# A change to a kernel

A Trainium2 kernel in Tile. Each change is traced through the code before it is run; then its result is given, and at the end why.

## The inputs

From the reference program:

~~~python
D_MODEL = 1024
BATCH = 1
SEQ = 256
DEPTH = 1
MEM_LEN = 256
HEAD_DIM = 64
N_HEADS = D_MODEL // HEAD_DIM
N_KV_GROUPS = 4
HEADS_PER_GROUP = N_HEADS // N_KV_GROUPS
CMP_BLOCK = 32
CMP_STRIDE = 16
SEL_BLOCK = 64
SEL_TOP_N = 16
WINDOW = 512
Q_BLOCK = 128
SEL_Q_CHUNK = 16
CONV_CH = D_MODEL
CONV_WIDTH = 31
X_HEADS = 4
X_HEAD_DIM = D_MODEL // X_HEADS
D_FF = int(math.ceil(8 * D_MODEL / 3 / 256)) * 256
REL_BUCKETS = 32
REL_MAX_DIST = 128
EPS = 1e-6
SPLIT_SIZES = (
    2 * CONV_CH,
    N_HEADS * HEAD_DIM,
    N_KV_GROUPS * HEAD_DIM,
    N_KV_GROUPS * HEAD_DIM,
    N_KV_GROUPS * HEAD_DIM,
    N_KV_GROUPS * HEAD_DIM,
    N_KV_GROUPS * HEAD_DIM,
    N_KV_GROUPS * HEAD_DIM,
    3 * N_HEADS,
    D_MODEL,
    D_MODEL,
)
N_IN = sum(SPLIT_SIZES)
SPLIT_POINTS = tuple(int(v) for v in np.cumsum(SPLIT_SIZES)[:-1])
D_MIX = D_MODEL
D_A = D_MIX // 2
D_B = D_MIX - D_A
A_GROUPS = 8
A_GROUP_DIM = D_A // A_GROUPS
CHUNK = 128
B_HEADS = 8
N_KEYS = 128
def setup_inputs(seed=0):
    out = dict(first_inputs(seed))
    for name, value in second_inputs(seed + 1).items():
        if name != "x":
            out[name + "_2"] = value
    return out
def setup_inputs(seed=0):
    import zlib
    import numpy as np
    out = dict(_drawn_inputs(seed))
    spreads = {}
    factors = {'norm_mix_g': 3.104,
     'conv_ln_g': 2.726,
     'norm_x_g': 6.649,
     'ln_v_g_2': 10.55,
     'ln_v_b_2': 9.861,
     'b_spatial_2': 10.412,
     'out_norm_a_g_2': 10.774,
     'out_norm_b_g_2': 10.305,
     'norm2_g_2': 9.936,
     'final_norm_g_2': 8.178,
     'conv_dw_b': 3.234,
     'conv_ln_b': 4.726,
     'norm_ffn_g': 4.305}
    for name, (base, spread) in spreads.items():
        noise = np.random.default_rng([zlib.crc32(name.encode()), seed]).standard_normal(out[name].shape)
        drawn = base * np.exp(spread * noise) if base else spread * noise
        out[name] = __import__('jax').numpy.asarray(drawn.astype(out[name].dtype))
    for name, factor in factors.items():
        out[name] = (out[name] * factor).astype(out[name].dtype)
    return out
~~~

## The kernel

This version passes the check below. Parts that the changes do not touch are left out, as marked.

~~~python
import math
from collections import deque
from contextlib import ExitStack
import numpy as np
import concourse.bass as bass
import concourse.tile as tile
from concourse import mybir
from concourse._compat import with_exitstack
from concourse.masks import make_identity
F32 = mybir.dt.float32
F32R = mybir.dt.float32r
U32 = mybir.dt.uint32
BF16 = mybir.dt.bfloat16
ACTF = mybir.ActivationFunctionType
# ... lines 15 to 17 left out
P = 128
S = 256
D = 1024
KK = D // P
DFF = 2816
EPS = 1e-6
NEG = -1e30
CW = 31
N_CMP = 15
N_EXP = 16384
CF = 2048
class Stream:
    def __init__(self, nc, raws, pairs, chunks, plain):
        self.nc, self.free, self.pairs, self.chunks, self.plain = nc, list(raws), pairs, chunks, plain
        self.n_loaded = self.n_split = self.n_used = 0
        self.raw, self.parts, self.late = deque(), deque(), []
        self.ahead = len(pairs) - 1
        self.kept = self.retired = None
    def load(self):
        while self.free and self.n_loaded < len(self.chunks):
            src = self.chunks[self.n_loaded][1]
            buf = self.free.pop(0)
            n = src.shape[1]
            self.nc.sync.dma_start(out=buf[:, 0:n], in_=src)
            self.raw.append((buf, n))
            self.n_loaded += 1
    def release(self, buf):
        if buf is self.retired:
            self.retired = None
        else:
            self.free.append(buf)
# ... lines 49 to 54 left out
    def split(self, upto):
        while self.n_split < min(upto, len(self.chunks)):
            self.load()
            buf, n = self.raw.popleft()
            raw = buf[:, 0:n]
            if self.chunks[self.n_split][0] in self.plain:
                self.parts.append(raw)
                self.kept = buf
            else:
                pair = self.pairs.pop(0)
                self.pairs.append(pair)
                hi, lo = (t[:, 0:n] for t in pair)
                self.nc.scalar.copy(out=hi, in_=raw)
                self.nc.vector.tensor_tensor(out=lo, in0=raw, in1=hi.bitcast(F32), op=ALU.subtract)
                self.parts.append((hi, lo))
                self.release(buf)
                self.load()
            self.n_split += 1
    def give_back(self):
        self.release(self.kept)
        self.load()
    def add_pair(self, pair):
        self.pairs.insert(0, pair)
        self.ahead += 1
    def drop_pair(self, pair):
        self.pairs = [p for p in self.pairs if p is not pair]
        self.ahead -= 1
    def flush(self):
        late, self.late = self.late, []
        for f in late:
            f()
    def defer(self, f):
        self.late.append(f)
    def next(self, name, ahead=None):
        assert self.chunks[self.n_used][0] == name, (self.chunks[self.n_used][0], name)
        self.split(self.n_used + 1 + (self.ahead if ahead is None else ahead))
        self.n_used += 1
        self.flush()
        return self.parts.popleft()
def drive(g):
    return next(g, "end") != "end"
@with_exitstack
def tile_model(ctx: ExitStack, tc: tile.TileContext, I: dict, out: bass.AP, dbg=None):
    nc = tc.nc
    V, A, T = nc.vector, nc.scalar, nc.tensor
    ctx.enter_context(tc.manual_schedule())
    bg = deque()
    def run_bg(budget):
        while bg and budget > 0:
            cost, f = bg.popleft()
            f()
            budget -= cost
# ... lines 107 to 112 left out
    const = ctx.enter_context(tc.tile_pool(name="const", bufs=1))
    xnt_p = ctx.enter_context(tc.tile_pool(name="xnt", bufs=1))
# ... lines 115 to 118 left out
    def listed(*names):
        for nm in names:
            if isinstance(nm, tuple):
                nm, at = nm
                chunks.append((nm, I[nm][at]))
            elif len(I[nm].shape) == 2:
# ... lines 125 to 135 stand in the diff
    raws = fixed(const, 3, F32, "raw")
    dense = ctx.enter_context(ExitStack())
    par = dense.enter_context(tc.tile_pool(name="par", bufs=1))
    st = Stream(nc, raws, list(zip(his, los)), chunks, ("mem", "cmp_w1"))
    def mm_tile():
        return ps_mm.tile([P, 512], F32, tag="mm", name="mm")
    def tp_tile():
        return ps_tp.tile([P, 512], F32, tag="tp", name="tp")
    ident = const.tile([P, P], F32, name="ident")
    make_identity(nc, ident)
    expo = const.tile([P, 2], F32, name="expo")
    nc.gpsimd.memset(expo, -0.5)
    x_dram = tc.dram_tile([P, 2, D], F32, name="x_dram")
    def split3(hi, lo, src):
        A.copy(out=hi, in_=src)
        V.tensor_tensor(out=lo, in0=src, in1=hi.bitcast(F32), op=ALU.subtract)
# ... lines 152 to 173 left out
    def cols2(name, ah, al, evac, ahead=None):
        w = st.next(name, ahead)
        ps = mm_tile()
        form2(ps[:, 0:S], w, ah, al, 0)
        yield
        form2(ps[:, S:2 * S], w, ah, al, 1)
        st.defer(lambda: evac(ps))
        yield
    def cols1(name, ah, al, evac):
        pp = [mm_tile(), mm_tile()]
        for c in range(2):
            w = st.next(name)
            for tt in range(2):
                form1(pp[tt], w, ah, al, 4 * c, 4, tt, 0, 512, c == 0, c == 1)
                if c == 1:
                    st.defer(lambda tt=tt: evac(tt, pp[tt]))
                yield
# ... lines 191 to 197 stand in the diff
            for tt in range(2):
                for hf in range(2):
                    form1(pp[tt][hf], w, ah, al, 2 * c, 2, tt, hf * 512, 512, c == 0, False)
        c = n_chunks - 2
        w0 = st.next(name)
        w1 = st.next(name, 0)
        for tt in range(2):
            for hf in range(2):
# ... lines 206 to 220 stand in the diff
    def rms_scale(pool, dst, src, width, gain):
        junk = pool.tile([P, D], BF16, tag="junk", bufs=1, name="junk")
        ss = pool.tile([P, 1], F32, tag="ss", name="ss")
        A.activation(out=junk[:, 0:width], in_=src, func=ACTF.Square, accum_out=ss)
        rstd_of(ss, ss, 1.0 / width, 1)
        V.scalar_tensor_tensor(out=dst, in0=src, scalar=ss, in1=gain, op0=ALU.mult, op1=ALU.mult)
    def transpose_split(src, hh, hl, tt, by=None):
        for c in range(0, KK, 4):
            ps = tp_tile()
            for k in range(4):
                o, i = ps[:, k * P:(k + 1) * P], src[:, (c + k) * P:(c + k + 1) * P]
                if by is None:
                    T.transpose(out=o, in_=i, identity=ident)
                else:
                    T.matmul(out=o, lhsT=i, rhs=by, start=True, stop=True)
            pv = ps.rearrange("p (k t) -> p k t", k=4)
            a = hh[:, c:c + 4, tt * P:(tt + 1) * P]
            b = hl[:, c:c + 4, tt * P:(tt + 1) * P]
            A.copy(out=a, in_=pv)
            V.tensor_tensor(out=b, in0=pv, in1=a.bitcast(F32), op=ALU.subtract)
    res = dense.enter_context(tc.tile_pool(name="res", bufs=1))
    ht_p = dense.enter_context(tc.tile_pool(name="ht", bufs=1))
    wk = dense.enter_context(tc.tile_pool(name="wk", bufs=2))
    def x_tile():
# ... lines 245 to 251 stand in the diff
        return t
    def new_ht():
        hh = ht_p.tile([P, KK, S], F32R, tag="hh", name="hh")
# ... lines 255 to 261 stand in the diff
            c = slice(hf * 512, (hf + 1) * 512)
# ... lines 263 to 283 stand in the diff
    cbias = m1.tile([P, 2, 16, 16], F32, name="cbias")
# ... lines 285 to 301 stand in the diff
    brev = []
    for n, tag in enumerate(("cacc", "qT")):
# ... lines 304 to 309 stand in the diff
    for n, nm in enumerate(("conv_dw_b", "conv_ln_g", "conv_ln_b")):
        nc.gpsimd.dma_start(out=cvec[:, n, :], in_=I[nm])
    cm0 = m1.tile([P, 16], F32, name="cm0")
# ... lines 313 to 316 left out
    nc.gpsimd.dma_start(out=cpos, in_=I["cmp_pos"])
    cw2 = m1.tile([64, 2, 64], F32, name="cw2")
    nc.gpsimd.dma_start(out=cw2, in_=I["cmp_w2"])
# ... lines 320 to 357 stand in the diff
    def conv_tap(j, w):
        V.scalar_tensor_tensor(out=cacc[:, j, :], in0=vpad[:, j, w:w + S], scalar=dww[:, j, w:w + 1],
# ... lines 360 to 366 stand in the diff
                for w in range(CW):
                    for i in (j - 1, j):
                        bg.append((0.4, (lambda i=i: conv_first(i)) if w == 0 else (lambda i=i, w=w: conv_tap(i, w))))
# ... lines 370 to 375 stand in the diff
    nsa = res.tile([P, 2, D], F32, tag="x", name="nsa")
    nsah = nsa.rearrange("p t (h d) -> p t h d", h=16)
    zkv = m1.tile([P, 2, 4, S], F32, tag="ynew", name="zkv")
# ... lines 379 to 385 stand in the diff
                nc.gpsimd.dma_start(out=zkv[0:64, n, g, :], in_=src)
                nc.gpsimd.dma_start(out=zkv[64:P, n, g, 0:S - 1], in_=src[:, 1:S])
        return evac
    for n in range(2):
        all_of(cols2("w_c", hh, hl, z_evac(n)), 1.2)
    qT = m1.tile([P, 8, S], F32, tag="qT", name="qT")
# ... lines 392 to 397 stand in the diff
    nc.gpsimd.memset(zs, 0.0)
    cw1 = st.next("cmp_w1").rearrange("p (n l e) -> p n l e", n=2, l=16)
    def compress():
# ... lines 401 to 410 left out
        w2d = m2.tile([P, 4, P], F32, tag="pT", name="w2d")[0:64, 0, :].rearrange("p (a d) -> p a d", a=2)
        V.tensor_copy(out=w2d, in_=bc(cw2[:, 0:1, :], [64, 2, 64]))
        ps = tp_tile()
        T.matmul(out=ps[:, 0:64], lhsT=w2d.rearrange("p a d -> p (a d)"),
                 rhs=zs[:, 0, :, :].rearrange("p g n -> p (g n)"), start=True, stop=True)
        V.tensor_copy(out=kcT.rearrange("p g n -> p (g n)"), in_=ps[:, 0:64])
        for hf in range(2):
            zr = m2.tile([P, 4, P], F32, tag="pT", name="zr")[0:64, 0, :].rearrange("p (h n) -> p h n", h=8)
# ... lines 419 to 421 left out
            T.matmul(out=ps[:, 0:64], lhsT=zr.rearrange("p h n -> p (h n)"), rhs=cw2[:, 1, :], start=True, stop=True)
            V.tensor_tensor(out=vbd[:, hf, :, :], in0=bc(ps[:, 0:64].unsqueeze(1), [P, 8, 64]),
                            in1=bc(bd16.unsqueeze(2), [P, 8, 64]), op=ALU.mult)
# ... lines 425 to 438 stand in the diff
                            in1=cbias[:, tt].rearrange("p (g e r) n -> p g e (r n)", g=2, e=2)[:, :, e], op=ALU.add)
        mx = m2.tile([P, 16], F32, tag="cmx", name="cmx")
        V.tensor_reduce(out=mx, in_=sc, axis=AX.X, op=ALU.max)
        V.tensor_tensor(out=sc, in0=sc, in1=bc(mx.unsqueeze(2), [P, 16, 16]), op=ALU.subtract)
        A.activation(out=sc, in_=sc, func=ACTF.Exp)
# ... lines 444 to 447 left out
        V.tensor_reduce(out=sm, in_=sc, axis=AX.X, op=ALU.add)
        V.tensor_scalar(out=sm, in0=sm, scalar1=1e-30, scalar2=None, op0=ALU.max)
        V.reciprocal(out=sm, in_=sm)
# ... lines 451 to 464 stand in the diff
    vsw = m1.tile([P, 2, 2, S], F32, name="vsw")
    cp = compress()
    for _ in cols1("w_v", hh, hl, lambda tt, ps: A.copy(out=vsw[:, tt, :, :].rearrange("p b n -> p (b n)"), in_=ps)):
# ... lines 468 to 471 left out
    for tt in range(2):
        ps = mm_tile()
# ... lines 474 to 479 left out
        A.activation(out=gate[:, tt, :], in_=ps[:, 0:48], func=ACTF.Sigmoid)
# ... lines 481 to 483 left out
    def attention():
        jobs = [(g, tt, r) for g in range(4) for tt in (1, 0) for r in range(4)]
        state = {}
        def scores(job):
# ... lines 488 to 491 left out
            T.matmul(out=sv, lhsT=qT[po:po + 64, (g // 2) * 4 + r, tt * P:(tt + 1) * P],
                     rhs=ksw[po:po + 64, g // 2, :, 0:n], start=True, stop=True)
            if r == 0:
# ... lines 495 to 501 stand in the diff
                                       op0=ALU.add, op1=ALU.min, accum_out=mx[:, br:br + 1])
                A.activation(out=pr[:, br, 0:n], in_=sn[:, br, 0:n], func=ACTF.Exp, scale=-1.0,
                             bias=mx[:, br:br + 1], accum_out=state["sums"][:, r, br:br + 1])
            return job, pr, state["sums"]
        def transposed(job, pr, sums):
            g, tt, r = job
            nk = tt + 1
            tps = tp_tile()
            for br in range(2):
                for c in range(nk):
                    o = (br * nk + c) * P
                    T.transpose(out=tps[:, o:o + P], in_=pr[:, br, c * P:(c + 1) * P], identity=ident)
            pT = m2.tile([P, 4, P], F32, tag="pT", name="pT").rearrange("p c q -> p (c q)")[:, 0:2 * nk * P]
            A.copy(out=pT, in_=tps[:, 0:2 * nk * P])
            return job, pT.rearrange("p (b c q) -> p b c q", b=2, c=nk), sums
        def values(job, pv, sums):
# ... lines 518 to 526 left out
            if r == 3:
# ... lines 528 to 531 left out
                tmp = m2.tile([P, 4, 2, 64], F32, tag="sn", name="pvs")
                V.tensor_tensor(out=tmp.rearrange("p h b d -> p (h b) d"), in0=acc.rearrange("p h b d -> p (h b) d"),
                                in1=bc(cf.rearrange("p h b -> p (h b)").unsqueeze(2), [P, 8, 64]), op=ALU.mult)
# ... lines 535 to 570 stand in the diff
    sq = m1.tile([P, 4096], F32, tag="bias", name="sq")[:, 0:2048].rearrange("p (j t) -> p j t", j=KK)
    gens = [cols1("w_g", hh, hl, gate_evac(n)) for n in range(2)]
    mps = tp_tile()
    mm3(mps[:, 0:S], [(ones_c, cacc[:, j, :]) for j in range(KK)])
    V.tensor_tensor(out=cacc, in0=cacc, in1=bc(mps[:, 0:S].unsqueeze(1), [P, KK, S]), op=ALU.subtract)
    A.activation(out=sq, in_=cacc, func=ACTF.Square)
    all_of(gens[0])
    vps = tp_tile()
    for tt in range(2):
# ... lines 580 to 591 stand in the diff
    ch = m1.tile([P, KK, S], F32R, tag="vpad", name="ch")
    cl = m1.tile([P, KK, S], F32R, tag="qT", name="cl")
    for j in range(0, KK, 4):
        split3(ch[:, j:j + 4], cl[:, j:j + 4], cacc[:, j:j + 4])
    while drive(gens[1]):
        pass
    def conv_evac(tt, hf, ps):
        c = slice(hf * 512, (hf + 1) * 512)
# ... lines 600 to 607 stand in the diff
    mix.close()
    ext = dense.enter_context(tc.tile_pool(name="ext", bufs=1))
    pair_x = tuple(fixed(ext, 1, F32R, nm)[0] for nm in ("hi_x", "lo_x"))
    st.add_pair(pair_x)
    xat = dense.enter_context(ExitStack())
    xa1 = xat.enter_context(tc.tile_pool(name="xa1", bufs=1))
    xa2 = xat.enter_context(tc.tile_pool(name="xa2", bufs=2))
# ... lines 615 to 621 stand in the diff
    ol_ = xa1.tile([P, KK, S], F32R, name="xol")
    xq = {}
    def x_query(h):
        w = st.next("xq_w")
        ps = tp_tile()
# ... lines 627 to 629 left out
        A.activation(out=t.rearrange("p c t -> p (c t)"), in_=ps, func=ACTF.Copy, scale=1.0 / 16)
# ... lines 631 to 633 left out
        ps = tp_tile()
        sv = ps.rearrange("p (t m) -> p t m", t=2)
        for tt in range(2):
            mm3(sv[:, tt, :], [(q[:, c, tt * P:(tt + 1) * P], xk[:, 2 * h + c, :]) for c in range(2)])
        mx = xa2.tile([P, 2], F32, tag="xmx", name="xmx")
        V.tensor_reduce(out=mx, in_=sv, axis=AX.X, op=ALU.max, negate=True)
        pr = xa2.tile([P, 2, S], F32, tag="xpr", name="xpr")
        sm = xa2.tile([P, 2], F32, tag="xsm", name="xsm")
        for tt in range(2):
            A.activation(out=pr[:, tt, :], in_=sv[:, tt, :], func=ACTF.Exp, bias=mx[:, tt:tt + 1], accum_out=sm[:, tt:tt + 1])
        V.reciprocal(out=sm, in_=sm)
        for tt in range(2):
# ... lines 646 to 648 left out
        tps = tp_tile()
        tv = tps.rearrange("p (c t q) -> p c t q", c=2, t=2)
        for tt in range(2):
            for c in range(2):
                T.transpose(out=tv[:, c, tt, :], in_=pr[:, tt, c * P:(c + 1) * P], identity=ident)
        pT = xa2.tile([P, 2, S], F32, tag="xpT", name="xpT")
        A.copy(out=pT.rearrange("p c q -> p (c q)"), in_=tps)
        return pT
    def x_values(h, pT):
        ops = tp_tile()
# ... lines 659 to 662 left out
    xo = [[mm_tile() for _ in range(2)] for _ in range(2)]
    def x_out(c):
        w = st.next("xo_w")
        for tt in range(2):
# ... lines 667 to 670 left out
    for h in range(4):
        pr = x_scores(h)
# ... lines 673 to 675 left out
            x_out(h - 1)
        pT = x_transposed(pr)
        x_values(h, pT)
# ... lines 679 to 689 stand in the diff
    f1 = ffn.enter_context(tc.tile_pool(name="f1", bufs=1))
    f2 = ffn.enter_context(tc.tile_pool(name="f2", bufs=2))
    fh = f1.tile([P, DFF // P, S], F32R, name="fh")
    fl_ = f1.tile([P, DFF // P, S], F32R, name="fl")
    def ffn_evac(j):
        def evac(ps):
            hid = f2.tile([P, S], F32, tag="hid", name="hid")
            A.activation(out=hid, in_=ps[:, 0:S], func=ACTF.Silu)
            V.tensor_tensor(out=hid, in0=hid, in1=ps[:, S:2 * S], op=ALU.mult)
            split3(fh[:, j, :], fl_[:, j, :], hid)
        return evac
    for j in range(DFF // P):
        all_of(cols2("ffn_in_w", hh, hl, ffn_evac(j)))
    g_f = f1.tile([P, D], F32, name="g_f")
    A.dma_start(out=g_f, in_=I["final_norm_g"].partition_broadcast(P))
# ... lines 705 to 720 stand in the diff
    s1 = b2.enter_context(tc.tile_pool(name="s1", bufs=1))
    s2 = b2.enter_context(tc.tile_pool(name="s2", bufs=2))
    mixo = s1.tile([P, 2, D], F32, name="mixo")
# ... lines 724 to 731 left out
    gv512 = s1.tile([P, 4, 512], F32, name="gv512")
    for n, nm in enumerate(("ln_v_g_2", "ln_v_b_2", "out_norm_a_g_2", "out_norm_b_g_2")):
        nc.gpsimd.dma_start(out=gv512[:, n, :], in_=I[nm].partition_broadcast(P))
    dqT = res.tile([P, 2, 4, S], F32, tag="xk", name="dqT")
# ... lines 736 to 741 stand in the diff
            A.activation(out=src.rearrange("p h a d -> p (h a d)"), in_=ps, func=ACTF.Copy, scale=0.125 if n == 0 else 1.0)
            dst = s2.tile([P, 8, 2, 32], F32, tag="rdst", name="rdst")
            cos = bc(rope[:, tt, 0:1, :], [P, 8, 32])
# ... lines 745 to 765 left out
        for _ in cols1("w_qkv_2", hh, hl, rope_evac(n)):
# ... lines 767 to 770 left out
    for _ in cols1("w_qkv_2", hh, hl, lambda tt, ps: A.copy(out=dv[:, tt, :], in_=ps)):
# ... lines 772 to 776 left out
    def dilated():
        jobs = [(tt, h) for tt in range(2) for h in range(8)]
# ... lines 779 to 794 left out
        def transposed(job, pr, sums):
            tps = tp_tile()
            for c in range(2):
                T.transpose(out=tps[:, c * P:(c + 1) * P], in_=pr[:, c * P:(c + 1) * P], identity=ident)
            pT = s2.tile([P, 2, P], F32, tag="dpT", name="dpT")
            A.copy(out=pT.rearrange("p c q -> p (c q)"), in_=tps[:, 0:256])
            return job, pT, sums
        def values(job, pT, sums):
            tt, h = job
            if h == 0:
                state["pv"] = ps_pv.tile([P, 8, 64], F32, tag="pv", name="pv")
            mm3(state["pv"][:, h, :], [(pT[:, c, :], dv[:, c, h * 64:(h + 1) * 64]) for c in range(2)])
            if h == 7:
                V.reciprocal(out=sums, in_=sums)
                V.tensor_tensor(out=bout[:, tt, :].rearrange("p (h d) -> p h d", h=8), in0=state["pv"],
                                in1=bc(sums.unsqueeze(2), [P, 8, 64]), op=ALU.mult)
                rms_scale(wk, mixo[:, tt, 512:], bout[:, tt, :], 512, gv512[:, 3, :])
        p1 = p2 = None
        for job in jobs + [None, None]:
            p0 = scores(job) if job else None
            q1 = transposed(*p1) if p1 else None
            if p2:
# ... lines 817 to 838 stand in the diff
            pv = ps.rearrange("p (g n d) -> p g n d", g=4, n=2)
            for g in range(4):
                gg = 4 * c + g
                T.matmul(out=pv[:, g, :, :], lhsT=wsT[:, gg, :], rhs=vn[:, :, gg * 64:(gg + 1) * 64], start=True, stop=True)
            for tt in range(2):
# ... lines 844 to 860 stand in the diff
    for tt in range(2):
        transpose_split(mixo[:, tt, :], yh, yl, tt)
    xnh = xnt_p.tile([P, 2, KK, S], F32R, tag="xnt", name="xnt")
# ... lines 864 to 870 stand in the diff
    dense.close()
    peer = ctx.enter_context(tc.tile_pool(name="peer", bufs=1))
    skT = peer.tile([P, 2, P], F32, name="skT")
    A.dma_start(out=skT, in_=I["sub_keys_2"])
    iota_f = peer.tile([P, P], F32, name="iota_f")
    A.dma_start(out=iota_f, in_=I["c_iota"])
# ... lines 877 to 903 left out
        def evac(ps):
            qts[h] = scr2[:, 6144 + (h % 2) * 512:6144 + (h % 2 + 1) * 512]
            A.copy(out=qts[h], in_=ps)
# ... lines 907 to 910 left out
        for tt in range(2):
# ... lines 912 to 914 left out
        def evac():
            A.copy(out=sco[:, :, h, :, :], in_=sps.rearrange("p (t a k) -> p t a k", t=2, a=2))
            to_dbg(f"s{h}", sco[:, :, h, :, :])
            for tt in range(2):
                for a in range(2):
                    topk(v16[:, tt, h, a, :], i16u[:, tt, h, a, :], sco[:, tt, h, a, :], 0.26)
        st.defer(evac)
    for h in range(8):
        for n, _ in enumerate(cols2("w_query_2", xh, xl, query_evac(h))):
# ... lines 924 to 967 left out
        V.tensor_tensor(out=s_[:, 0], in0=bc(iota_f.unsqueeze(1), [P, 4, P]),
                        in1=bc(idxT[:, 0, t0:t0 + 4].unsqueeze(2), [P, 4, P]), op=ALU.is_equal)
# ... lines 970 to 978 left out
        ps = tp_tile()
# ... lines 980 to 985 left out
        V.tensor_tensor(out=o[:, :, 0:there], in0=o[:, :, 0:there], in1=pv[:, :, 0:there], op=ALU.mult)
# ... lines 987 to 989 left out
        def evac():
            pv = ps.rearrange("p (i t) -> p i t", i=2)
            o = act[:, 2 * c:2 * c + 2, :]
            if n_t == 0:
                A.activation(out=o.rearrange("p i t -> p (i t)"), in_=ps, func=ACTF.Gelu_apprx_tanh)
                return
            if n_t < S:
                A.activation(out=o[:, :, n_t:], in_=pv[:, :, n_t:], func=ACTF.Gelu_apprx_tanh)
            A.activation(out=pv[:, :, 0:n_t], in_=pv[:, :, 0:n_t], func=ACTF.Gelu_apprx_tanh)
            V.tensor_tensor(out=o[:, :, 0:n_t], in0=o[:, :, 0:n_t], in1=pv[:, :, 0:n_t], op=ALU.mult)
# ... lines 1000 to 1007 left out
        for b, ps in [(b, weigh_products(b)) for b in todo]:
            weigh_act(b, ps, 2 * c)
        weighed = made
        ps = mm_tile()
# ... lines 1012 to 1045 left out
    wring = xnt_p.tile([P, 4, 2, 2, S], F32R, tag="xnt", name="wring")
    pp = [[mm_tile() for _ in range(2)] for _ in range(2)]
# ... lines 1048 to 1056 left out
        for tt in range(2):
# ... lines 1058 to 1062 left out
    junk = fin[:, 3072:4096]
    ss = fin[:, 4096:4098]
    nc.gpsimd.dma_start(out=x2, in_=x_dram)
    nc.gpsimd.dma_start(out=gf, in_=I["final_norm_g_2"].partition_broadcast(P))
    for tt in range(2):
        for hf in range(2):
            o = x2[:, tt, hf * 512:(hf + 1) * 512]
            V.tensor_tensor(out=o, in0=o, in1=pp[tt][hf], op=ALU.add)
        A.activation(out=junk, in_=x2[:, tt, :], func=ACTF.Square, accum_out=ss[:, tt:tt + 1])
        rstd_of(ss[:, tt:tt + 1], ss[:, tt:tt + 1], 1.0 / D, 1)
        V.scalar_tensor_tensor(out=x2[:, tt, :], in0=x2[:, tt, :], scalar=ss[:, tt:tt + 1], in1=gf, op0=ALU.mult, op1=ALU.mult)
# ... lines 1074 to 1102 left out
        "c_neg": np.tile(np.where(dist < 0, NEG, 0.0).astype(f), (16, 1)),
# ... lines 1104 to 1114 left out
    u, q, kc, vc, ks, vs, kw, vw, gates, g_conv, g_attn = [w[:, s:e] for s, e in zip(cut[:-1], cut[1:])]
# ... lines 1116 to 1160 left out
    for nm in ("norm_mix_g", "norm_x_g", "norm_ffn_g", "norm1_g_2", "norm2_g_2", "ln_v_g_2", "ln_v_b_2",
               "out_norm_a_g_2", "out_norm_b_g_2"):
# ... lines 1163 to 1178 left out
~~~

## The check

Each version is built for the chip and then run in the instruction-level simulator with its race detector on. The run must end, and the outputs must be finite and agree with the reference within bounds. A version can fail by a data race, a semaphore race, a deadlock, NaN or inf, wrong values, a read of memory that it has not written, or a refusal by the build. The simulator fills memory that was never written with NaN and refuses most reads of bytes that still belong to an earlier tile. Tile gives a tile its slot at its first write; tiles of one tag take their slots in the order in which the code first writes them, while other ready work may be reordered; a deadlock over slots is found when the kernel is built.

## Change 1, to the kernel above

~~~diff
--- before.py
+++ after.py
@@ -125,11 +125,11 @@
                 chunks.append((nm, I[nm]))
             else:
                 chunks.extend((nm, I[nm][c]) for c in range(I[nm].shape[0]))
-    listed("mem", ("xkv_k", 0), ("xkv_k", 1), "w_u", "w_k", "w_c", "w_q", "cmp_w1", "w_v", "w_gates",
-           "xkv_v", ("w_g", 4), ("w_g", 5), ("w_g", 6), ("w_g", 7),
-           ("w_g", 0), ("w_g", 1), ("w_g", 2), ("w_g", 3), "conv_pw_w", ("xkv_k", 2), "w_out", ("xkv_k", 3),
-           "xq_w", "xo_w",
-           "ffn_in_w", "ffn_out_w", "w_qkv_2", "w_uv_2", "w_out_2", "w_query_2", "expert_u_2", "expert_v_2")
+    listed("w_u", "w_k", "w_c", "w_q", "mem", "cmp_w1", "w_v", "w_gates",
+           ("xkv_k", 0), ("xkv_k", 1), ("xkv_k", 2), "xkv_v", ("w_g", 4), ("w_g", 5), ("w_g", 6), ("w_g", 7),
+           ("w_g", 0), ("w_g", 1), ("w_g", 2), ("w_g", 3), "conv_pw_w", "w_out", ("xkv_k", 3),
+           "xq_w", "xo_w", "ffn_in_w", "ffn_out_w", ("w_uv_2", 0), ("w_uv_2", 1), "w_qkv_2", ("w_uv_2", 2), ("w_uv_2", 3),
+           "w_out_2", "w_query_2", "expert_u_2", "expert_v_2")
     def fixed(pool, n, dt, name):
         return [pool.tile([P, CF], dt, name=f"{name}{k}") for k in range(n)]
     his, los = fixed(const, 2, F32R, "hi"), fixed(const, 2, F32R, "lo")
@@ -191,7 +191,22 @@
     def all_of(g, budget=0.0):
         for _ in g:
             run_bg(budget)
-    def rows_c(name, n_chunks, ah, al, evac, done=None, mid=None):
+    def finish(pp, evac, root=None, turn=None, mid=None):
+        for tt in range(2):
+            for hf in range(2):
+                evac(tt, hf, pp[tt][hf])
+            if root is not None:
+                root(tt)
+            if tt == 0 and st.ahead < 2:
+                st.split(st.n_used + 1)
+        if mid is not None:
+            mid()
+        if turn is not None:
+            turn(0)
+            turn(1)
+        st.split(st.n_used + st.ahead)
+        st.flush()
+    def rows_c(name, n_chunks, ah, al, **ends):
         pp = [[mm_tile() for _ in range(2)] for _ in range(2)]
         for c in range(n_chunks - 2):
             w = st.next(name)
@@ -206,15 +221,7 @@
                 form1(pp[tt][hf], w0, ah, al, 2 * c, 2, tt, hf * 512, 512, c == 0, False)
             for hf in range(2):
                 form1(pp[tt][hf], w1, ah, al, 2 * c + 2, 2, tt, hf * 512, 512, False, True)
-        for tt in range(2):
-            for hf in range(2):
-                evac(tt, hf, pp[tt][hf])
-            if done is not None:
-                done(tt)
-            if mid is not None and tt == 0:
-                mid()
-        st.split(st.n_used + 1)
-        st.flush()
+        finish(pp, **ends)
     def rstd_of(dst, ss, scale, n):
         V.tensor_scalar(out=dst, in0=ss, scalar1=scale, scalar2=EPS, op0=ALU.mult, op1=ALU.add)
         nc.gpsimd.tensor_tensor(out=dst, in0=dst, in1=bc(expo[:, 0:1], [P, n]), op=ALU.pow)
@@ -245,7 +252,8 @@
         return res.tile([P, 2, D], F32, tag="x", name="x")
     x = x_tile()
     for tt in range(2):
-        A.dma_start(out=x[:, tt, :], in_=I["x"][tt * P:(tt + 1) * P, :])
+        nc.sync.dma_start(out=x[:, tt, :], in_=I["x"][tt * P:(tt + 1) * P, :])
+    st.load()
     def gain_tile(name):
         t = par.tile([P, D], F32, tag="gain", bufs=1, name="gain")
         A.dma_start(out=t, in_=I[name].partition_broadcast(P))
@@ -255,7 +263,7 @@
         hl = ht_p.tile([P, KK, S], F32R, tag="hl", name="hl")
         return hh, hl
     def norm_steps(src, gain, hh, hl, xg):
-        ss = {}
+        ss, dg = {}, {}
         def half(tt, hf):
             if hf == 0:
                 ss[tt] = wk.tile([P, 2], F32, tag="ss2", name="ss2")
@@ -263,21 +271,22 @@
             junk = wk.tile([P, 512], BF16, tag="junk2", name="junk2")
             A.activation(out=junk, in_=src[:, tt, c], func=ACTF.Square, accum_out=ss[tt][:, hf:hf + 1])
             V.tensor_tensor(out=xg[:, tt, c], in0=src[:, tt, c], in1=gain[:, c], op=ALU.mult)
-        def done(tt):
+        def root(tt):
             r = wk.tile([P, 1], F32, tag="rs1", name="rs1")
             V.tensor_scalar(out=r, in0=ss[tt][:, 0:1], scalar1=ss[tt][:, 1:2], scalar2=D * EPS, op0=ALU.add, op1=ALU.add)
             nc.gpsimd.tensor_tensor(out=r, in0=r, in1=expo[:, 0:1], op=ALU.pow)
-            dg = wk.tile([P, P], F32, tag="diag", name="diag")
-            V.tensor_scalar(out=dg, in0=ident, scalar1=r, scalar2=32.0, op0=ALU.mult, op1=ALU.mult)
-            transpose_split(xg[:, tt, :], hh, hl, tt, by=dg)
-        return half, done
+            dg[tt] = wk.tile([P, P], F32, tag="diag", name="diag")
+            V.tensor_scalar(out=dg[tt], in0=ident, scalar1=r, scalar2=32.0, op0=ALU.mult, op1=ALU.mult)
+        def turn(tt):
+            transpose_split(xg[:, tt, :], hh, hl, tt, by=dg[tt])
+        return half, root, turn
     def residual_norm(x, gain, hh, hl, xg):
-        half, done = norm_steps(x, gain, hh, hl, xg)
+        half, root, turn = norm_steps(x, gain, hh, hl, xg)
         def evac(tt, hf, ps):
             o = x[:, tt, hf * 512:(hf + 1) * 512]
             V.tensor_tensor(out=o, in0=o, in1=ps, op=ALU.add)
             half(tt, hf)
-        return evac, done
+        return dict(evac=evac, root=root, turn=turn)
     mix = dense.enter_context(ExitStack())
     m1 = mix.enter_context(tc.tile_pool(name="m1", bufs=1))
     bias = m1.tile([P, 16, S], F32, tag="bias", name="bias")
@@ -285,17 +294,25 @@
     early = ExitStack()
     e1 = early.enter_context(tc.tile_pool(name="e1", bufs=1))
     rb = e1.tile([32, 16], F32, name="rb")
-    nc.gpsimd.dma_start(out=rb, in_=I["rel_bias"])
     oneh = e1.tile([32, 512], F32, name="oneh")
-    nc.gpsimd.dma_start(out=oneh, in_=I["c_bucket"])
     brow = e1.tile([16, 512], F32, name="brow")
-    nc.gpsimd.dma_start(out=brow, in_=I["c_neg"])
     flip = e1.tile([P, P], F32, name="flip")
-    nc.gpsimd.dma_start(out=flip, in_=I["c_flip"])
-    st.split(1)
+    gain = gain_tile("norm_mix_g")
+    for t, nm in ((rb, "rel_bias"), (oneh, "c_bucket"), (brow, "c_neg"), (flip, "c_flip")):
+        A.dma_start(out=t, in_=I[nm])
+    hh, hl = new_ht()
+    xg = m1.tile([P, 2, D], F32, tag="ynew", name="xg")
+    half, root, turn = norm_steps(x, gain, hh, hl, xg)
+    for tt in range(2):
+        half(tt, 0)
+        half(tt, 1)
+        root(tt)
     b_ps = tp_tile()
     T.matmul(out=b_ps[0:16, :], lhsT=rb, rhs=oneh, start=True, stop=True)
     V.tensor_tensor(out=brow, in0=b_ps[0:16, :], in1=brow, op=ALU.add)
+    turn(0)
+    turn(1)
+    st.split(1)
     b_dram = tc.dram_tile([16, 512], F32, name="b_dram")
     nc.gpsimd.dma_start(out=b_dram, in_=brow)
     b_ap = b_dram[:, :]
@@ -304,6 +321,8 @@
         t = m1.tile([P, 8, S], F32, tag=tag, name="brev")
         nc.gpsimd.dma_start(out=t, in_=bass.AP(tensor=b_ap.tensor, offset=b_ap.offset + n * 8 * 512, ap=[[1, P], [512, 8], [1, S]]))
         brev.append(t)
+    vpad = m1.tile([P, KK, CW - 1 + S], F32, tag="vpad", name="vpad")
+    nc.gpsimd.memset(vpad[:, :, 0:CW - 1], 0.0)
     dww = m1.tile([P, KK, CW], F32, name="dww")
     nc.gpsimd.dma_start(out=dww, in_=I["conv_dw_w"])
     cvec = m1.tile([P, 3, KK], F32, name="cvec")
@@ -320,38 +339,12 @@
     ones_c = m1.tile([P, P], F32, name="ones_c")
     nc.gpsimd.memset(ones_c, 1.0 / D)
     nc.gpsimd.memset(cbias, NEG)
-    hh, hl = new_ht()
-    xg = m1.tile([P, 2, D], F32, tag="ynew", name="xg")
-    half, done = norm_steps(x, gain_tile("norm_mix_g"), hh, hl, xg)
-    for tt in range(2):
-        half(tt, 0)
-        half(tt, 1)
-        done(tt)
-    memhl = xnt_p.tile([P, 2, KK, S], F32R, tag="xnt", name="memhl")
-    memh, meml = memhl[:, 0], memhl[:, 1]
-    xk = res.tile([P, 8, S], F32, tag="xk", name="xk")
-    xv = res.tile([P, 2, D], F32, tag="xv", name="xv")
-    split3(memh, meml, st.next("mem", 0).rearrange("p (k t) -> p k t", k=KK))
-    st.give_back()
-    def mem_keys(c, ahead=None):
-        return cols2("xkv_k", memh, meml,
-                     lambda ps: A.copy(out=xk[:, 2 * c:2 * c + 2, :].rearrange("p c t -> p (c t)"), in_=ps), ahead)
-    def mem_values_evac(n):
-        return lambda tt, ps: A.copy(out=xv[:, tt, n * 512:(n + 1) * 512], in_=ps)
-    all_of(mem_keys(0))
-    for n in range(2):
+    def bias_flip(n):
         for c in range(4):
             ps = tp_tile()
             T.matmul(out=ps, lhsT=flip, rhs=brev[n][:, 2 * c:2 * c + 2, :].rearrange("p h k -> p (h k)"), start=True, stop=True)
             A.copy(out=bias[:, 8 * n + 2 * c:8 * n + 2 * c + 2, :].rearrange("p h k -> p (h k)"), in_=ps)
-    nc.gpsimd.tensor_copy(out=cbias[:, 0, :, 0:7], in_=bias[:, :, 159::16])
-    nc.gpsimd.tensor_copy(out=cbias[:, 1, :, 0:15], in_=bias[:, :, 31::16])
-    early.close()
-    m2 = mix.enter_context(tc.tile_pool(name="m2", bufs=2))
-    all_of(mem_keys(1))
-    vpad = m1.tile([P, KK, CW - 1 + S], F32, tag="vpad", name="vpad")
-    nc.gpsimd.memset(vpad[:, :, 0:CW - 1], 0.0)
-    cacc = m1.tile([P, KK, S], F32, tag="cacc", name="cacc")
+    cacc = None
     def conv_first(j):
         V.tensor_scalar(out=cacc[:, j, :], in0=vpad[:, j, 0:S], scalar1=dww[:, j, 0:1],
                         scalar2=cvec[:, 0, j:j + 1], op0=ALU.mult, op1=ALU.add)
@@ -360,7 +353,7 @@
                                in1=cacc[:, j, :], op0=ALU.mult, op1=ALU.add)
     def glu_evac(j):
         def evac(ps):
-            sg = m2.tile([P, 2 * S], F32, tag="sn", name="sg")[:, 0:S]
+            sg = wk.tile([P, S], F32, tag="sg", name="sg")
             A.activation(out=sg, in_=ps[:, S:2 * S], func=ACTF.Sigmoid)
             V.tensor_tensor(out=vpad[:, j, CW - 1:], in0=ps[:, 0:S], in1=sg, op=ALU.mult)
             if j % 2:
@@ -370,6 +363,14 @@
         return evac
     for j in range(KK):
         all_of(cols2("w_u", hh, hl, glu_evac(j)), 1.2)
+        if j == 1:
+            bias_flip(0)
+            bias_flip(1)
+            nc.gpsimd.tensor_copy(out=cbias[:, 0, :, 0:7], in_=bias[:, :, 159::16])
+            nc.gpsimd.tensor_copy(out=cbias[:, 1, :, 0:15], in_=bias[:, :, 31::16])
+            early.close()
+            m2 = mix.enter_context(tc.tile_pool(name="m2", bufs=2))
+            cacc = m1.tile([P, KK, S], F32, tag="cacc", name="cacc")
     ksw = m1.tile([P, 2, 2, S], F32, name="ksw")
     for br in range(2):
         all_of(cols2("w_k", hh, hl, lambda ps, br=br: A.copy(out=ksw[:, :, br, :], in_=ps.rearrange("p (g t) -> p g t", g=2))), 1.2)
@@ -379,7 +380,7 @@
     nc.gpsimd.memset(zkv[64:P, :, :, S - 1:S], 0.0)
     def z_evac(n):
         def evac(ps):
-            kc = m2.tile([P, 2, S], F32, tag="pr", name="kc")
+            kc = m2.tile([P, 2, S], F32, tag="pr", bufs=3, name="kc")
             A.copy(out=kc.rearrange("p g t -> p (g t)"), in_=ps)
             for g in range(4):
                 src = kc[(g % 2) * 64:(g % 2) * 64 + 64, g // 2, :]
@@ -392,6 +393,17 @@
     for c in range(4):
         all_of(cols2("w_q", hh, hl, lambda ps, c=c: A.activation(
             out=qT[:, 2 * c:2 * c + 2, :].rearrange("p c t -> p (c t)"), in_=ps, func=ACTF.Copy, scale=0.125)), 1.2)
+    memhl = xnt_p.tile([P, 2, KK, S], F32R, tag="xnt", name="memhl")
+    memh, meml = memhl[:, 0], memhl[:, 1]
+    xk = res.tile([P, 8, S], F32, tag="xk", name="xk")
+    xv = res.tile([P, 2, D], F32, tag="xv", name="xv")
+    split3(memh, meml, st.next("mem").rearrange("p (k t) -> p k t", k=KK))
+    st.give_back()
+    def mem_keys(c, ahead=None):
+        return cols2("xkv_k", memh, meml,
+                     lambda ps: A.copy(out=xk[:, 2 * c:2 * c + 2, :].rearrange("p c t -> p (c t)"), in_=ps), ahead)
+    def mem_values_evac(n):
+        return lambda tt, ps: A.copy(out=xv[:, tt, n * 512:(n + 1) * 512], in_=ps)
     kcT = m1.tile([P, 4, 16], F32, name="kcT")
     vbd = m1.tile([P, 2, 8, 64], F32, name="vbd")
     zs = m1.tile([64, 2, 4, 16], F32, name="zs")
@@ -425,14 +437,14 @@
         yield
     gate = m1.tile([P, 2, 48], F32, name="gate")
     def cmp_attention(tt):
-        pss = [tp_tile(), tp_tile()]
+        pss = [mm_tile(), mm_tile()]
         for h in range(16):
             g, r = h // 4, h % 4
             po = (g % 2) * 64
             o = ((g // 2) * 4 + r) * 16
             T.matmul(out=pss[g % 2][:, o:o + 16], lhsT=qT[po:po + 64, (g // 2) * 4 + r, tt * P:(tt + 1) * P],
                      rhs=kcT[po:po + 64, g, :], start=True, stop=True)
-        sc = m2.tile([P, 512], F32, tag="sn", name="csc")[:, 0:256].rearrange("p (h n) -> p h n", h=16)
+        sc = m2.tile([P, 16, 16], F32, tag="csc", name="csc")
         for e in range(2):
             V.tensor_tensor(out=sc.rearrange("p (g e r) n -> p g e (r n)", g=2, e=2)[:, :, e],
                             in0=pss[e][:, 0:128].rearrange("p (g m) -> p g m", g=2),
@@ -451,14 +463,14 @@
         V.tensor_tensor(out=sm, in0=sm, in1=gate[:, tt, 0:16], op=ALU.mult)
         V.tensor_tensor(out=sc, in0=sc, in1=bc(sm.unsqueeze(2), [P, 16, 16]), op=ALU.mult)
         yield
-        tps = tp_tile()
+        tps = mm_tile()
         for hf in range(2):
             T.transpose(out=tps[:, hf * P:(hf + 1) * P], in_=sc[:, 8 * hf:8 * hf + 8, :].rearrange("p h n -> p (h n)"), identity=ident)
-        pT = m2.tile([P, 4, P], F32, tag="pT", name="cpT")[:, 0:2, :]
+        pT = m2.tile([P, 2, P], F32, tag="cpT", bufs=1, name="cpT")
         A.copy(out=pT.rearrange("p a q -> p (a q)"), in_=tps[:, 0:256])
         yield
         for hf in range(2):
-            ops = tp_tile()
+            ops = mm_tile()
             T.matmul(out=ops, lhsT=pT[:, hf, :], rhs=vbd[:, hf, :, :].rearrange("p h d -> p (h d)"), start=True, stop=True)
             A.copy(out=nsa[:, tt, 512 * hf:512 * (hf + 1)], in_=ops)
         yield
@@ -495,7 +507,7 @@
                 state["sums"] = m2.tile([P, 4, 2], F32, tag="sums", bufs=3, name="sums")
             sn = m2.tile([P, 2, S], F32, tag="sn", name="sn")
             mx = m2.tile([P, 2], F32, tag="mx", name="mx")
-            pr = m2.tile([P, 2, S], F32, tag="pr", name="pr")
+            pr = m2.tile([P, 2, S], F32, tag="pr", bufs=3, name="pr")
             b = bias[:, 4 * g + r, (1 - tt) * P:S]
             for br in range(2):
                 V.tensor_tensor_reduce(out=sn[:, br, 0:n], in0=sv[:, br, :], in1=b, scale=-1.0, scalar=3e38,
@@ -535,36 +547,39 @@
                 o = nsah[:, tt, 4 * g:4 * g + 4, :]
                 for br in range(2):
                     V.tensor_tensor(out=o, in0=o, in1=tmp[:, :, br, :], op=ALU.add)
-        p1 = p2 = None
-        for job in jobs + [None, None]:
-            p0 = scores(job) if job else None
-            q1 = transposed(*p1) if p1 else None
-            if p2:
-                values(*p2)
-            p1, p2 = p0, q1
+        scored, turned = deque(), deque()
+        for n in range(len(jobs) + 3):
+            if n >= 2 and scored:
+                turned.append(transposed(*scored.popleft()))
+            if n >= 3 and len(turned) > (n < len(jobs) + 2):
+                values(*turned.popleft())
+            if n < len(jobs):
+                scored.append(scores(jobs[n]))
             yield
     ysq = m1.tile([P, 2048], F32, tag="ynew", name="y")
     y = ysq.rearrange("p (t d) -> p t d", t=2)
     def gate_evac(n):
         return lambda tt, ps: A.activation(out=y[:, tt, n * 512:(n + 1) * 512], in_=ps, func=ACTF.Sigmoid)
     def fillers():
+        for c in range(3):
+            yield from mem_keys(c)
         for n in range(2):
             yield from cols1("xkv_v", memh, meml, mem_values_evac(n))
         for n in range(2):
-            yield from cols1("w_g", hh, hl, gate_evac(n))
+            yield from cols1("w_g", hh, hl, lambda tt, ps, n=n: A.copy(out=y[:, tt, n * 512:(n + 1) * 512], in_=ps))
     fl = fillers()
-    for tt in range(2):
-        for _ in cmp_attention(tt):
-            drive(fl)
-            run_bg(1.2)
+    cms = [cmp_attention(1), cmp_attention(0)]
     n = 0
     for _ in attention():
-        if n % 2 == 1:
+        if n % 3 != 2:
             drive(fl)
-        run_bg(1.2)
+        if n < 8:
+            drive(cms[n // 4])
+        run_bg(1.3)
         n += 1
     while drive(fl):
-        run_bg(1.2)
+        run_bg(1.3)
+    A.activation(out=y, in_=y, func=ACTF.Sigmoid)
     st.flush()
     V.tensor_tensor(out=nsa, in0=nsa, in1=y, op=ALU.mult)
     run_bg(1e9)
@@ -580,12 +595,12 @@
         mm3(vps[:, tt:tt + 1], [(sq[:, j, tt * P:(tt + 1) * P], ones_c[:, 0:1]) for j in range(KK)])
     crs = m1.tile([P, 2], F32, name="crs")
     rstd_of(crs, vps[:, 0:2], 1.0, 2)
-    dg = m1.tile([P, 2, P], F32, name="cdiag")
+    dg = m2.tile([P, 2, S], F32, tag="sn", name="cdiag")[:, :, 0:P]
     for tt in range(2):
         V.tensor_scalar(out=dg[:, tt, :], in0=ident, scalar1=crs[:, tt:tt + 1], scalar2=float(D), op0=ALU.mult, op1=ALU.mult)
     drive(gens[1])
     rps = tp_tile()
-    T.matmul(out=rps[:, 0:S], lhsT=ones_c, rhs=dg.rearrange("p t q -> p (t q)"), start=True, stop=True)
+    T.matmul(out=rps[:, 0:S], lhsT=ones_c, rhs=dg, start=True, stop=True)
     V.tensor_tensor(out=cacc, in0=cacc, in1=bc(rps[:, 0:S].unsqueeze(1), [P, KK, S]), op=ALU.mult)
     for j in range(KK):
         A.activation(out=cacc[:, j, :], in_=cacc[:, j, :], func=ACTF.Silu, scale=cvec[:, 1, j:j + 1], bias=cvec[:, 2, j:j + 1])
@@ -600,8 +615,7 @@
         V.tensor_tensor(out=y[:, tt, c], in0=y[:, tt, c], in1=ps, op=ALU.mult)
         V.tensor_tensor(out=y[:, tt, c], in0=y[:, tt, c], in1=nsa[:, tt, c], op=ALU.add)
     yh, yl = new_ht()
-    rows_c("conv_pw_w", 4, ch, cl, conv_evac, done=lambda tt: transpose_split(y[:, tt, :], yh, yl, tt),
-           mid=lambda: all_of(mem_keys(2, 0)))
+    rows_c("conv_pw_w", 4, ch, cl, evac=conv_evac, turn=lambda tt: transpose_split(y[:, tt, :], yh, yl, tt))
     to_dbg("y", y)
     x = x_tile()
     nc.gpsimd.dma_start(out=x, in_=I["x"].rearrange("(t p) d -> p t d", p=P))
@@ -615,7 +629,7 @@
     xg = xa1.tile([P, 2, D], F32, name="xg")
     nh = xa1.tile([P, KK, S], F32R, name="xnh")
     nl = xa1.tile([P, KK, S], F32R, name="xnl")
-    rows_c("w_out", 4, yh, yl, *residual_norm(x, gain_tile("norm_x_g"), nh, nl, xg), mid=lambda: all_of(mem_keys(3, 0)))
+    rows_c("w_out", 4, yh, yl, **residual_norm(x, gain_tile("norm_x_g"), nh, nl, xg), mid=lambda: all_of(mem_keys(3, 0)))
     hh, hl = nh, nl
     to_dbg("x1", x)
     oh_ = xa1.tile([P, KK, S], F32R, name="xoh")
@@ -679,11 +693,7 @@
     x_out(3)
     gain = gain_tile("norm_ffn_g")
     hh, hl = new_ht()
-    evac, done = residual_norm(x, gain, hh, hl, xg)
-    for tt in range(2):
-        for hf in range(2):
-            evac(tt, hf, xo[tt][hf])
-        done(tt)
+    finish(xo, **residual_norm(x, gain, hh, hl, xg))
     to_dbg("x2", x)
     xat.close()
     ffn = dense.enter_context(ExitStack())
@@ -705,16 +715,36 @@
     g_1 = gain_tile("norm1_g_2")
     xg = f1.tile([P, 2, D], F32, name="xg")
     hh, hl = new_ht()
-    half, done = norm_steps(x, g_1, hh, hl, xg)
-    def add_evac(tt, hf, ps):
-        o = x[:, tt, hf * 512:(hf + 1) * 512]
-        V.tensor_tensor(out=o, in0=o, in1=ps, op=ALU.add)
-    def two_norms(tt):
-        rms_scale(wk, x[:, tt, :], x[:, tt, :], D, g_f)
-        for hf in range(2):
-            half(tt, hf)
-        done(tt)
-    rows_c("ffn_out_w", DFF // 256, fh, fl_, add_evac, done=two_norms)
+    xg1 = f1.tile([P, 2, D], F32, name="xg1")
+    ssq, dgs, r1s = {}, {}, {}
+    def evac4(tt, hf, ps):
+        c = slice(hf * 512, (hf + 1) * 512)
+        V.tensor_tensor(out=x[:, tt, c], in0=x[:, tt, c], in1=ps, op=ALU.add)
+        if hf == 0:
+            ssq[tt] = wk.tile([P, 2, 2], F32, tag="ssq", name="ssq")
+        V.tensor_tensor(out=xg1[:, tt, c], in0=x[:, tt, c], in1=g_f[:, c], op=ALU.mult)
+        for k, src in enumerate((x, xg1)):
+            junk = wk.tile([P, 512], BF16, tag="junk2", name="junk2")
+            A.activation(out=junk, in_=src[:, tt, c], func=ACTF.Square, accum_out=ssq[tt][:, k, hf:hf + 1])
+        V.tensor_tensor(out=xg[:, tt, c], in0=xg1[:, tt, c], in1=g_1[:, c], op=ALU.mult)
+    def root4(tt):
+        sq_ = ssq[tt]
+        r1 = wk.tile([P, 1], F32, tag="rs1", name="rs1")
+        r2 = wk.tile([P, 1], F32, tag="rs2", name="rs2")
+        V.tensor_scalar(out=r1, in0=sq_[:, 0, 0:1], scalar1=sq_[:, 0, 1:2], scalar2=1.0 / D, op0=ALU.add, op1=ALU.mult)
+        V.tensor_scalar(out=r1, in0=r1, scalar1=EPS, scalar2=None, op0=ALU.add)
+        nc.gpsimd.tensor_tensor(out=r1, in0=r1, in1=expo[:, 0:1], op=ALU.pow)
+        V.tensor_scalar(out=r2, in0=sq_[:, 1, 0:1], scalar1=sq_[:, 1, 1:2], scalar2=r1, op0=ALU.add, op1=ALU.mult)
+        V.tensor_scalar(out=r2, in0=r2, scalar1=r1, scalar2=1.0 / D, op0=ALU.mult, op1=ALU.mult)
+        V.tensor_scalar(out=r2, in0=r2, scalar1=EPS, scalar2=None, op0=ALU.add)
+        nc.gpsimd.tensor_tensor(out=r2, in0=r2, in1=expo[:, 0:1], op=ALU.pow)
+        dgs[tt] = wk.tile([P, P], F32, tag="diag", name="diag")
+        V.tensor_scalar(out=dgs[tt], in0=ident, scalar1=r1, scalar2=r2, op0=ALU.mult, op1=ALU.mult)
+        r1s[tt] = r1
+    def turn4(tt):
+        transpose_split(xg[:, tt, :], hh, hl, tt, by=dgs[tt])
+        V.tensor_scalar(out=x[:, tt, :], in0=xg1[:, tt, :], scalar1=r1s[tt], scalar2=None, op0=ALU.mult)
+    rows_c("ffn_out_w", DFF // 256, fh, fl_, evac=evac4, root=root4, turn=turn4)
     to_dbg("x4", x)
     ffn.close()
     b2 = dense.enter_context(ExitStack())
@@ -736,6 +766,20 @@
     dv = s1.tile([P, 2, 512], F32, name="dv")
     aout = s1.tile([P, 2, 512], F32, name="aout")
     bout = s1.tile([P, 2, 512], F32, name="bout")
+    ug = s1.tile([P, 2, 512], F32, name="ug")
+    vn = s1.tile([P, 2, 512], F32, name="vn")
+    def v_evac(tt, ps):
+        A.activation(out=vn[:, tt, :], in_=ps, func=ACTF.Gelu_apprx_tanh)
+        stt = s2.tile([P, 6], F32, tag="bst", name="bst")
+        V.bn_stats(out=stt, in_=vn[:, tt, :])
+        mv = s2.tile([P, 2], F32, tag="bmv", name="bmv")
+        V.bn_aggr(out=mv, in_=stt)
+        rs = s2.tile([P, 1], F32, tag="brs", name="brs")
+        rstd_of(rs, mv[:, 1:2], 1.0, 1)
+        V.tensor_scalar(out=vn[:, tt, :], in0=vn[:, tt, :], scalar1=mv[:, 0:1], scalar2=rs, op0=ALU.subtract, op1=ALU.mult)
+        V.tensor_tensor(out=vn[:, tt, :], in0=vn[:, tt, :], in1=gv512[:, 0, :], op=ALU.mult)
+        V.tensor_tensor(out=vn[:, tt, :], in0=vn[:, tt, :], in1=gv512[:, 1, :], op=ALU.add)
+    all_of(cols1("w_uv_2", hh, hl, v_evac))
     def rope_evac(n):
         def evac(tt, ps):
             src = s2.tile([P, 8, 2, 32], F32, tag="rsrc", name="rsrc")
@@ -817,22 +861,8 @@
                 values(*p2)
             p1, p2 = p0, q1
             yield
-    ug = s1.tile([P, 2, 512], F32, name="ug")
-    vn = s1.tile([P, 2, 512], F32, name="vn")
-    def v_evac(tt, ps):
-        A.activation(out=vn[:, tt, :], in_=ps, func=ACTF.Gelu_apprx_tanh)
-        stt = s2.tile([P, 6], F32, tag="bst", name="bst")
-        V.bn_stats(out=stt, in_=vn[:, tt, :])
-        mv = s2.tile([P, 2], F32, tag="bmv", name="bmv")
-        V.bn_aggr(out=mv, in_=stt)
-        rs = s2.tile([P, 1], F32, tag="brs", name="brs")
-        rstd_of(rs, mv[:, 1:2], 1.0, 1)
-        V.tensor_scalar(out=vn[:, tt, :], in0=vn[:, tt, :], scalar1=mv[:, 0:1], scalar2=rs, op0=ALU.subtract, op1=ALU.mult)
-        V.tensor_tensor(out=vn[:, tt, :], in0=vn[:, tt, :], in1=gv512[:, 0, :], op=ALU.mult)
-        V.tensor_tensor(out=vn[:, tt, :], in0=vn[:, tt, :], in1=gv512[:, 1, :], op=ALU.add)
     def gating():
-        yield from cols1("w_uv_2", hh, hl, v_evac)
-        yield from cols1("w_uv_2", hh, hl, lambda tt, ps: A.activation(out=ug[:, tt, :], in_=ps, func=ACTF.Gelu_apprx_tanh))
+        yield from cols1("w_uv_2", hh, hl, lambda tt, ps: A.copy(out=ug[:, tt, :], in_=ps))
         st.flush()
         for c in range(2):
             ps = mm_tile()
@@ -844,17 +874,18 @@
                 o = aout[:, tt, c * 256:(c + 1) * 256].rearrange("p (g d) -> p g d", g=4)
                 V.tensor_tensor(out=o, in0=pv[:, :, tt, :], in1=bc(bsT[:, 4 * c:4 * c + 4].unsqueeze(2), [P, 4, 64]), op=ALU.add)
             yield
-        for tt in range(2):
-            V.tensor_tensor(out=aout[:, tt, :], in0=aout[:, tt, :], in1=ug[:, tt, :], op=ALU.mult)
-            rms_scale(wk, mixo[:, tt, 0:512], aout[:, tt, :], 512, gv512[:, 2, :])
     gt = gating()
     n = 0
     for _ in dilated():
         n += 1
-        if n % 3 != 0 or n < 6:
+        if n % 3 == 2:
             drive(gt)
     while drive(gt):
         pass
+    for tt in range(2):
+        A.activation(out=ug[:, tt, :], in_=ug[:, tt, :], func=ACTF.Gelu_apprx_tanh)
+        V.tensor_tensor(out=aout[:, tt, :], in0=aout[:, tt, :], in1=ug[:, tt, :], op=ALU.mult)
+        rms_scale(wk, mixo[:, tt, 0:512], aout[:, tt, :], 512, gv512[:, 2, :])
     to_dbg("a_out", aout)
     to_dbg("b_out", bout)
     yh, yl = new_ht()
@@ -864,7 +895,7 @@
     xh, xl = xnh[:, 0], xnh[:, 1]
     xg = res.tile([P, 2, D], F32, tag="xv", name="xg")
     st.drop_pair(pair_x)
-    rows_c("w_out_2", 4, yh, yl, *residual_norm(x, gain_tile("norm2_g_2"), xh, xl, xg))
+    rows_c("w_out_2", 4, yh, yl, **residual_norm(x, gain_tile("norm2_g_2"), xh, xl, xg))
     to_dbg("x5", x)
     A.dma_start(out=x_dram, in_=x)
     b2.close()
~~~

### Trace

1. Hunks in order.
- `listed(...)`: "mem" moves from the head to directly before "cmp_w1"; `w_uv_2` is split around `w_qkv_2`.
- `finish`, `rows_c`: evacuations, roots, `mid`, then turns; `st.split` calls.
- x loads move to the sync queue, with `st.load()`.
- `norm_steps`: `done` becomes `root` and `turn`; tags "rs1", "diag".
- Early part: gain, norm and bias reordered; `vpad` earlier; `bias_flip` after `w_u` chunk 1; `early.close()`, `m2`, `cacc` there; `sg` in `wk`.
- "pr" gets 3 buffers; tags "csc" and "cpT"; PSUM tiles move from tp to mm.
- `memhl`, `xk`, `xv` and `st.next("mem")` move after `w_q`.
- `attention` uses deques; `fillers` gains the memory keys; `cms` is interleaved.
- `cdiag` uses tag "sn"; conv, `w_out` and FFN tails use `finish`; a combined double norm (`evac4`, `root4`, `turn4`).
- `v_evac` moves before rope; the gelu of `ug` moves last.

2. Stream indices. `w_u` is used 8 times (0 to 7), `w_k` twice (8, 9), `w_c` twice (10, 11), `w_q` four times (12 to 15). Hence mem is 16, cmp_w1 is 17 and `w_v` starts at 18; `cols1` takes two chunks, so 18 and 19. The code uses them in the same order, so the name assertion in `next` holds.

3. Question: does `give_back` still return the buffer of mem? `Stream` is built with `("mem", "cmp_w1")` as plain and two pairs, so `self.ahead = len(pairs) - 1` is 1. `pair_x` arrives only after `mix.close()`. For a plain chunk, `split` runs `self.parts.append(raw)` and `self.kept = buf`. `kept` is one variable, not a queue.

4. By hand. At `st.next("w_q")` for c=3, `n_used` is 15 and `split(15 + 1 + 1)` splits up to index 16. That takes mem's raw buffer, call it A; `kept` = A. The other two, B and C, hold indices 17 and 18, since `load` fills every free buffer in chunk order. Then `st.next("mem")`, now without the old second argument 0, has `n_used` 16 and calls `split(18)`. Index 17 is cmp_w1: `raw.popleft()` gives B, it is plain, and `kept` = B. `parts` is now mem (A), cmp_w1 (B); `next` returns A's part.

5. `split3(memh, meml, ...)` thus reads the right memory data out of A. The following `st.give_back()` runs `self.release(self.kept)`, which is B, not A. Unless B happens to be `retired` (the setter stands in lines left out, and no printed line calls it before this point), B is appended to `free`. `give_back` then calls `self.load()`: `n_loaded` is 19, and `nc.sync.dma_start(out=buf[:, 0:n], in_=src)` writes chunk 19, the second chunk of `w_v`, into B.

6. Does anything read cmp_w1 from B before that DMA? `cw1 = st.next("cmp_w1")` comes later in the code and only wraps the view of B in a rearrange; the reads are in `compress()`, driven during the `w_v` loop, later still. Index 18 or 19 does not move cmp_w1 elsewhere. The dependency tracking of the tile keeps the order as issued: first the cmp_w1 load, then the `w_v` load, then the reads. So the compression reads `w_v` weights. The view `n=2, l=16, e` is 2048 elements if e is 64, and `form1` reads 4 groups of 512, also 2048, so the overwrite covers the view. B is initialised and the same fixed tile, so neither NaN nor a stale-tile refusal follows.

7. Does the Stream also run out of raw buffers, which would stop the build first? A is lost, B is returned early, and a later give-back for cmp_w1 (its call is in lines left out) would return B again. The count of entries stays as before: two during compress, three afterwards. `popleft` on an empty deque is therefore not shown. B may then be listed twice, which could spoil further weight chunks; these are still finite values.

8. Was the old list exposed? There mem was index 0 and `st.next("mem", 0)` kept index 1 unsplit; the neighbour was `xkv_k`, which is not plain. So the hazard comes with the adjacency and the dropped 0.

9. Early hunk: is `cacc` None when a tap runs? `glu_evac(1)` is deferred and flushed in the `next` for j=2, after the `j == 1` branch assigned `cacc`. Only odd j appends background work. `kc` uses `m2` later, `sg` now uses `wk`. That closes.

10. `attention`: at n=2 job 0 is transposed, at n=3 `len(turned)` is 2 > 1 and job 0's values run. In the middle each n transposes n-2 and values n-3. At n=34 the test is `> 0`, and the last job leaves. Jobs start with tt=1, matching `cms = [cmp_attention(1), cmp_attention(0)]`: values of r=3 first add to `nsa` for tt=1 at n=6, after drives 0 to 3, and for tt=0 at n=10, after drives 4 to 7. The printed yields fit, though part of the generator is left out.

11. `finish` with `mid`: the four mm tiles have their evacuations issued before `mem_keys(3, 0)` takes another, so no slot wait on a later reader is formed. `turn` follows `root`, which wrote `dg[tt]`; "diag" has two buffers. Closed.

12. `root4`: r2 is r1²·sum(xg1²)/D + EPS, to the power -0.5; the diagonal holds r1·r2, and `turn4` scales `xg1` by `r1`. "rs1" has two buffers, both tt live: right. PSUM stays with ScalarE, VectorE and TensorE; GpSimd touches only SBUF, as the Trainium skill's page "PSUM — Partial Sum Buffer" requires.

13. `v_evac` moved before rope: it consumes `w_uv_2` chunks 0 and 1, the list puts them before `w_qkv_2`, and `gating` takes 2 and 3. `gv512` and `vn` exist by then. Closed.

14. Weighing: the overwrite in step 5 is certain on every schedule, since it is fixed by the tracing of the code. Compressed keys and values would be formed with foreign weights and enter `nsa`, so the outputs are expected to be finite and off. No race, cycle or refusal was found that comes earlier. The forecast is wrong values.

Verdict before the run: it gives wrong values (chance of passing: 5 in 100).

### Result

The version read memory that it had not written, or went out of bounds.

~~~text
RuntimeError: Attempt to read data for sbuf tensor y_1440 (id: 74) accessed memory that's potentially conflicting with
  - zkv_837 (line 379, id: 57)
~~~

## Trying a fix

The message names a read of `y`, whose bytes still belong to `zkv` (line 379); both have tag "ynew". `cols1` passes its evacuations to `st.defer`, and only a later `st.next` or `st.flush` runs them. The last `w_g` group in `fillers` has no following `next`, so after `while drive(fl)` the copies into `y[:, tt, 512:1024]` are pending. The change's added `A.activation(out=y, in_=y, func=ACTF.Sigmoid)` stands before `st.flush()` and reads that unwritten half. A repair has to flush first; one swap does it, and also stops raw values from overwriting the sigmoid. `gating` already flushes before the gelu of `ug`. Steps 3 to 5 name a separate fault: with lookahead 1, `kept` is cmp_w1's buffer at mem's `give_back`. Restoring the argument 0 keeps mem's.

~~~diff
--- before.py
+++ after.py
@@ -398,5 +398,5 @@
     xk = res.tile([P, 8, S], F32, tag="xk", name="xk")
     xv = res.tile([P, 2, D], F32, tag="xv", name="xv")
-    split3(memh, meml, st.next("mem").rearrange("p (k t) -> p k t", k=KK))
+    split3(memh, meml, st.next("mem", 0).rearrange("p (k t) -> p k t", k=KK))
     st.give_back()
     def mem_keys(c, ahead=None):
@@ -580,6 +580,6 @@
     while drive(fl):
         run_bg(1.3)
+    st.flush()
     A.activation(out=y, in_=y, func=ACTF.Sigmoid)
-    st.flush()
     V.tensor_tensor(out=nsa, in0=nsa, in1=y, op=ALU.mult)
     run_bg(1e9)
~~~

The flush writes both remaining halves of `y` before the in-place sigmoid reads them. At mem, `split(17)` leaves cmp_w1 unsplit, so `give_back` frees mem's buffer and chunk 19 loads there; cmp_w1 and chunk 18 stay queued. Neither edit adds a tile or space. What could remain is a slot or give-back detail in left-out lines, or wrong values later in the reworked tails, which the first message would have hidden. A pass is likely. Chance of passing: 86 in 100.

The patched version passed the check.

The passing run confirms that the two edits together suffice; the patched version was not run on a chip. Moving the flush cures the fault of the message. The restored 0 had no run of its own, so it rests on the code: it gives up the early split of cmp_w1 at `st.next("mem", 0)`. Another place to mend would be `kept`, which still holds one buffer and would fail again for plain neighbours split ahead.

## Why change 1 failed

The rule that decides comes from the stated check: the simulator refuses most reads of bytes that still belong to an earlier tile, and the read of `y` by this activation is one of them. Before the change the Sigmoid sat inside `gate_evac`, so it read PSUM and wrote `y`, and `st.flush()` preceded the first read of `y`. By the code's order a chip would be harmed too (not run): the late copies would overwrite that half with raw gates, so `nsa` would be multiplied by values without Sigmoid.

The trace in hindsight. No step visited the added `A.activation(out=y, in_=y, func=ACTF.Sigmoid)`. Step 1 does not list it, step 10 stops at the `cms` interleaving, and step 14 expects no refusal earlier than the wrong values. No step asked whether exhausting `fl` had written all of `y`.

Steps 3 to 7 describe a second fault that the printed code supports, and the patched version removes it with the argument 0. Step 6 is false in what the compression would read: the first `st.next("w_v")` calls `split(20)`, which splits chunk 19 out of B, releases B and loads chunk 21 into it before the loop body can drive `compress()`. The weights would still be foreign, but not those of `w_v`. No run shows that fault alone. Its values would be compared only at the end, after the read that stopped the first run, so ranking it first was wrong.

To carry over. When work is moved out of a deferred evacuation into one operation over the whole tile, check that the last deferred writes are flushed before that operation is issued, because an exhausted generator does not flush them.
